# A change to a kernel

A Trainium2 kernel in Tile. Each change is traced through the code before it is run; then its result is given, and at the end why.

## The inputs

From the reference program:

~~~python
D_MODEL = 2048
BATCH = 1
SEQ = 512
DEPTH = 1
DEC_BATCH = 8
DEC_SEQ = 1
PAST_LEN = 4096
PAGE_SIZE = 128
MIX_WIDTH = D_MODEL
DN_WIDTH = MIX_WIDTH // 2
DN_HEADS = 8
DN_HEAD_DIM = DN_WIDTH // DN_HEADS
CONV_W = 4
CHUNK = 64
POOL_WIDTH = MIX_WIDTH - DN_WIDTH
POOL_WINDOWS = (2, 4, 8, 16)
N_POOL_GROUPS = len(POOL_WINDOWS)
POOL_GROUP = POOL_WIDTH // N_POOL_GROUPS
POOL_BUF = max(POOL_WINDOWS) - 1
D_FF = -(-8 * D_MODEL // (3 * 256)) * 256
IN_COLS = 4 * DN_WIDTH + 2 * DN_HEADS + POOL_WIDTH
EPS = 1e-6
kernel_name = "hymba_gdn_pool_decoder_step"
_drawn_inputs = setup_inputs
def setup_inputs(seed: int = 0) -> dict:
    key = jax.random.key(seed)
    ks = jax.random.split(key, 20)
    f32 = jnp.float32
    def nrm(k, shape, scale):
        return jax.random.normal(k, shape, f32) * scale
    x_prompt = nrm(ks[0], (BATCH, SEQ, D_MODEL), 1.0)
    x_sample = nrm(ks[1], (DEC_BATCH, DEC_SEQ, D_MODEL), 1.0)
    state_delta = nrm(ks[2], (DEPTH, DEC_BATCH, DN_HEADS, DN_HEAD_DIM, DN_HEAD_DIM), DN_HEAD_DIM ** -0.5)
    state_conv = nrm(ks[3], (DEPTH, DEC_BATCH, CONV_W - 1, 3 * DN_WIDTH), 1.0)
    state_pool = nrm(ks[4], (DEPTH, DEC_BATCH, POOL_BUF, POOL_WIDTH), 1.0)
    norm_mix = 1.0 + nrm(ks[5], (DEPTH, D_MODEL), 0.02)
    w_in = nrm(ks[6], (DEPTH, D_MODEL, IN_COLS), D_MODEL ** -0.5)
    conv_w = nrm(ks[7], (DEPTH, CONV_W, 3 * DN_WIDTH), CONV_W ** -0.5)
    a_log = jnp.log(jax.random.uniform(ks[8], (DEPTH, DN_HEADS), f32, 1.0, 16.0))
    dt = jnp.exp(jax.random.uniform(ks[9], (DEPTH, DN_HEADS), f32, math.log(1e-3), math.log(1e-1)))
    dt_bias = dt + jnp.log(-jnp.expm1(-dt))
    dn_norm = 1.0 + nrm(ks[10], (DEPTH, DN_HEAD_DIM), 0.02)
    w_pool = nrm(ks[11], (DEPTH, N_POOL_GROUPS, POOL_GROUP, POOL_GROUP), POOL_GROUP ** -0.5)
    pool_scale = 1.0 + nrm(ks[12], (DEPTH, POOL_WIDTH), 0.1)
    w_out = nrm(ks[13], (DEPTH, MIX_WIDTH, D_MODEL), (2 * DEPTH * MIX_WIDTH) ** -0.5)
    norm_ffn = 1.0 + nrm(ks[14], (DEPTH, D_MODEL), 0.02)
    w_gate_up = nrm(ks[15], (DEPTH, D_MODEL, 2 * D_FF), D_MODEL ** -0.5)
    w_down = nrm(ks[16], (DEPTH, D_FF, D_MODEL), (2 * DEPTH * D_FF) ** -0.5)
    norm_final = 1.0 + nrm(ks[17], (D_MODEL,), 0.02)
    return {"x_prompt": x_prompt, "x_sample": x_sample,
            "state_delta": state_delta, "state_conv": state_conv, "state_pool": state_pool,
            "norm_mix": norm_mix, "w_in": w_in, "conv_w": conv_w, "a_log": a_log,
            "dt_bias": dt_bias, "dn_norm": dn_norm, "w_pool": w_pool, "pool_scale": pool_scale,
            "w_out": w_out, "norm_ffn": norm_ffn, "w_gate_up": w_gate_up, "w_down": w_down,
            "norm_final": norm_final}
def setup_inputs(seed=0):
    import zlib
    import numpy as np
    out = dict(_drawn_inputs(seed))
    spreads = {}
    factors = {'dn_norm': 8.0, 'norm_ffn': 5.457, 'norm_final': 2.816}
    for name, (base, spread) in spreads.items():
        noise = np.random.default_rng([zlib.crc32(name.encode()), seed]).standard_normal(out[name].shape)
        drawn = base * np.exp(spread * noise) if base else spread * noise
        out[name] = __import__('jax').numpy.asarray(drawn.astype(out[name].dtype))
    for name, factor in factors.items():
        out[name] = (out[name] * factor).astype(out[name].dtype)
    return out
~~~

## The kernel

This version passes the check below. Parts that the changes do not touch are left out, as marked.

~~~python
from contextlib import ExitStack
import concourse.bass as bass
import concourse.tile as tile
from concourse import mybir
from concourse._compat import with_exitstack
from concourse.masks import make_identity
F32 = mybir.dt.float32
F32R = mybir.dt.float32r
I32 = mybir.dt.int32
AF = mybir.ActivationFunctionType
ALU = mybir.AluOpType
AX = mybir.AxisListType
PSUM = bass.MemoryType.PSUM
DRAM = bass.MemoryType.DRAM
P = 128
D = 2048
KT = D // P
NB = 8
SEQ = 512
NTOK = NB + SEQ
H = 8
NCH = 4
FF = 5632
FT = FF // P
EPS = 1e-6
POOLBUF = 15
CHUNKS = ((0, 264), (264, 520))
HALF = NTOK // 2
FP = FT // 2
SIZES = (7, 7, 8)
HG = 8
BUFS = {
# ... lines 33 to 35 left out
SKEW = 3
AHEAD = 2000
class Weave:
    def __init__(self):
        self.tracks, self.wait, self.now = ([], []), [0, 0], 0
    def add(self, task, track=0, delay=0):
        self.tracks[track].append((task, self.now + delay))
    def step(self):
        self.now += 1
        for i, tasks in enumerate(self.tracks):
            self.wait[i] -= 1
            while tasks and self.wait[i] <= 0 and self.now >= tasks[0][1]:
                n = next(tasks[0][0], None)
                if n is None:
                    tasks.pop(0)
                else:
                    self.wait[i] = n
    def finish(self, track):
        while self.tracks[track]:
            self.step()
@with_exitstack
def decoder_kernel(ctx, tc, x_prompt, x_sample, state_delta, state_conv, state_pool, norm_mix, w_in,
# ... lines 58 to 61 left out
    te, act, dve, pool, sp = nc.tensor, nc.scalar, nc.vector, nc.gpsimd, nc.sync
    const = ctx.enter_context(tc.tile_pool(name="const", bufs=1))
    dram = ctx.enter_context(tc.tile_pool(name="dram", bufs=1, space=DRAM))
    ps_mm = ctx.enter_context(tc.tile_pool(name="ps_mm", bufs=3, space=PSUM))
    ps_dn = ctx.enter_context(tc.tile_pool(name="ps_dn", bufs=5, space=PSUM))
    wpl = ctx.enter_context(tc.tile_pool(name="wpl", bufs=3))
    xs_ = ExitStack()
    xpl = xs_.enter_context(tc.tile_pool(name="xpl", bufs=1))
    mpl = ctx.enter_context(tc.tile_pool(name="mpl", bufs=1, side="right"))
    c1s = ExitStack()
    c1 = c1s.enter_context(tc.tile_pool(name="c1", bufs=1, side="right"))
    def pst():
        return ps_dn.tile([P, 512], F32, tag="dn", name="dn")
    ident = const.tile([P, P], F32, name="ident")
    make_identity(nc, ident)
    ones = const.tile([P, P], F32, name="ones")
    pool.memset(ones, 1.0)
    triu = c1.tile([P, P], F32, name="triu")
    pool.affine_select(out=triu, in_=ones, compare_op=ALU.is_ge, fill=0.0, base=0,
                       pattern=[[1, P]], channel_multiplier=-1)
    stril = c1.tile([P, P], F32, name="stril")
    pool.affine_select(out=stril, in_=ones, compare_op=ALU.is_gt, fill=0.0, base=0,
                       pattern=[[-1, P]], channel_multiplier=1)
    mneg = c1.tile([P, P], F32, name="mneg")
# ... lines 86 to 88 left out
    striu = c1.tile([P, P], F32, name="striu")
    pool.affine_select(out=striu, in_=ones, compare_op=ALU.is_gt, fill=0.0, base=0,
                       pattern=[[1, P]], channel_multiplier=-1)
    i32 = c1.tile([P, 32], F32, name="i32")
    s32 = c1.tile([P, 32], F32, name="s32")
# ... lines 94 to 97 left out
    mhalf = const.tile([P, 8], F32, name="mhalf")
    pool.memset(mhalf, -0.5)
    epst = const.tile([P, 1], F32, name="epst")
    pool.memset(epst, EPS)
    xh = xpl.tile([P, KT, NTOK], F32R, name="xh")
    xl = xpl.tile([P, KT, NTOK], F32R, name="xl")
    mixa = mpl.tile([P, 8, NTOK], F32, name="mixa")
    mixb = mpl.tile([P, 8, NTOK], F32, name="mixb")
    mix = [mixa[:, k, :] for k in range(8)] + [mixb[:, k, :] for k in range(8)]
    xhk = [xh[:, k, :] for k in range(KT)]
    xlk = [xl[:, k, :] for k in range(KT)]
    xs_d = dram.tile([KT, P, NTOK], F32, name="xs_d")
    h_d = dram.tile([KT, P, NTOK], F32, name="h_d")
    a_d = dram.tile([FP, P, 8, HALF], F32, name="a_d")
    weave = Weave()
    def granule(view, k0, n, mcols, parts=None):
        raw = wpl.tile([P, HG * P], F32, tag="raw", name="raw")
        hi = wpl.tile([P, HG * P], F32R, tag="hi", name="hi")
        lo = wpl.tile([P, HG * P], F32R, tag="lo", name="lo")
        f = n * mcols
        def load():
            sp.dma_start(raw[:, :f].rearrange("p (k c) -> p k c", k=n), view[:, k0:k0 + n, :])
        def cut(eng):
            if eng is act:
                act.copy(hi[:, :f], raw[:, :f])
            else:
                dve.tensor_tensor(lo[:, :f], raw[:, :f], hi[:, :f].bitcast(F32), op=ALU.subtract)
# ... lines 125 to 131 left out
        return (hi[:, :f].rearrange("p (k c) -> p k c", k=n),
                lo[:, :f].rearrange("p (k c) -> p k c", k=n))
    def weights(view, K, parts=None):
        ng = -(-K // HG)
        sizes = [K // ng + (1 if i < K % ng else 0) for i in range(ng)]
        out = []
        k0 = 0
        for n in sizes:
            hi, lo = granule(view, k0, n, P, parts)
            for j in range(n):
                out.append((hi[:, j, :], lo[:, j, :]))
            k0 += n
        return out
    def accumulators():
        return [ps_mm.tile([P, c1 - c0], F32, tag="mm", name="mm") for c0, c1 in CHUNKS]
    def step(acc, w, hi, lo, ci, k):
        c0, c1 = CHUNKS[ci]
        wh, wl = w[k]
        te.matmul(acc[ci], wh, hi[k][:, c0:c1], start=(k == 0), stop=False)
        te.matmul(acc[ci], wh, lo[k][:, c0:c1], start=False, stop=False)
        te.matmul(acc[ci], wl, hi[k][:, c0:c1], start=False, stop=(k == len(w) - 1))
    def product(w, hi, lo, evict, acc=None, done=0, skew=SKEW):
        K = len(w)
        acc = acc or accumulators()
        def finish(ci):
            with tc.high_priority(offset=AHEAD):
                evict(ci, *CHUNKS[ci], acc[ci])
# ... lines 159 to 170 left out
    def split(hi, lo, src):
        act.copy(hi, src)
        dve.tensor_tensor(lo, src, hi.bitcast(F32), op=ALU.subtract)
    def part(hk, half, k0=0, k1=8):
        return (mixa, mixb)[hk][:, k0:k1, HALF * half:HALF * half + HALF]
    def subtract(dst, a, b, eng=dve):
        n = dst.shape[1]
        for r in (slice(0, n // 2), slice(n // 2, n)):
            eng.tensor_tensor(dst[:, r, :], a[:, r, :], b[:, r, :], op=ALU.subtract)
    def mixed(k0, k1):
        b11, t1, b21, b22 = (part(hk, half, k0, k1) for hk in range(2) for half in range(2))
        subtract(b22, b22, t1)
        subtract(b21, b21, b22)
        subtract(t1, b22, b11, pool)
    def pow_mhalf(out, src):
        n = src.shape[0]
        pool.tensor_tensor(out, src, mhalf[:n, :src.shape[1]], op=ALU.pow)
    def rsqrt_wide(r, v, t):
        act.activation(t, v, AF.Sqrt)
        dve.reciprocal(r, t)
        dve.tensor_tensor(t, v, r, op=ALU.mult)
        dve.tensor_tensor(t, t, r, op=ALU.mult)
        dve.tensor_scalar(t, t, -0.5, 1.5, op0=ALU.mult, op1=ALU.add)
        dve.tensor_tensor(r, r, t, op=ALU.mult)
    def win_view(c0):
        return w_in[0].rearrange("(k p) c -> p k c", p=P)[:, :, c0:c0 + P]
    prm = const.tile([P, 160], F32, name="prm")
    wba_raw = c1.tile([P, KT, 16], F32, name="wba_raw")
    wba = c1.tile([P, KT, 32], F32R, name="wba")
    adt = c1.tile([P, 2 * H], F32, name="adt")
    def cw(i, t):
        return prm[:, i * 24 + t:i * 24 + t + 1]
    def nmix(k):
        return prm[:, 96 + k:97 + k]
    def nffn(k):
        return prm[:, 112 + k:113 + k]
    def nfin(k):
        return prm[:, 128 + k:129 + k]
    def pscale(k):
        return prm[:, 144 + k:145 + k]
    dnw = prm[:, 152:153]
    with tc.tile_pool(name="ph0", bufs=2) as ph0, tc.high_priority(offset=10 * AHEAD), tc.manual_schedule():
        pr1 = ph0.tile([P, P], F32, name="pr1", bufs=1)
        pr2 = ph0.tile([32, P], F32, name="pr2", bufs=1)
        ss0 = ph0.tile([P, 10], F32, name="ss0", bufs=1)
        rs0 = ph0.tile([P, 8], F32, name="rs0", bufs=1)
        rb = ph0.tile([P, NTOK], F32, name="rb", bufs=1)
        sel = ph0.tile([P, NB], F32, name="sel", bufs=1)
        xts = [ph0.tile([P, D if ti else P], F32, name=f"xt{ti}", bufs=1) for ti in range(5)]
        def span(ti):
            return slice(NB + P * (ti - 1), NB + P * ti) if ti else slice(0, NB)
        def square_sums(ti, eng, cols=slice(0, D), j=0):
            src, out = xts[ti][:, cols], ss0[:, 2 * ti + j:2 * ti + j + 1]
            sq = ph0.tile([P, D], mybir.dt.bfloat16, name=f"sq{j}", bufs=1)[:, :src.shape[1]]
            if eng is act:
                act.activation(sq, src, AF.Square, accum_out=out)
            else:
                dve.scalar_tensor_tensor(sq, src, 1.0, src, op0=ALU.mult, op1=ALU.mult, accum_out=out)
        def roots(ti, parts=1):
            s, r = ss0[:, 2 * ti:2 * ti + 1], rs0[:, ti:ti + 1]
            if parts == 2:
                dve.tensor_tensor(s, s, ss0[:, 2 * ti + 1:2 * ti + 2], op=ALU.add)
            dve.tensor_scalar(s, s, 1.0 / D, EPS, op0=ALU.mult, op1=ALU.add)
            pow_mhalf(r, s)
        def spread(ti):
            dg = ph0.tile([P, P], F32, name="dg")
            dve.tensor_scalar(dg, ident, rs0[:, ti:ti + 1], None, op0=ALU.mult)
            pb = pst()
            te.matmul(pb[:, :P], ones, dg, start=True, stop=True)
            return pb
        def rows(ti, pb):
            dve.tensor_copy(rb[:, span(ti)], pb[:, :P])
        class Block:
            def __init__(self, ti, kg):
                self.ti, self.kg = ti, kg
                self.half = (mixa, mixb)[kg // 2]
                self.raw = self.half[:, 4 * (kg % 2):4 * (kg % 2) + 4, span(ti)]
                self.hi = xh[:, 4 * kg:4 * kg + 4, span(ti)]
                self.lo = xl[:, 4 * kg:4 * kg + 4, span(ti)]
            def turn(self):
                self.pt = pt = pst()
                for kk in range(4):
                    k = 4 * self.kg + kk
                    te.transpose(pt[:, kk * P:(kk + 1) * P], xts[self.ti][:, k * P:(k + 1) * P], ident)
            def fetch(self):
                act.copy(self.raw, self.pt.rearrange("p (k c) -> p k c", k=4))
            def norm(self):
                self.xm = ph0.tile([P, 4, P], F32, name="xm", bufs=4)
                for kk in range(4):
                    dve.scalar_tensor_tensor(self.xm[:, kk, :], self.raw[:, kk, :], nmix(4 * self.kg + kk),
                                             rb[:, span(self.ti)], op0=ALU.mult, op1=ALU.mult)
            def high(self):
                act.copy(self.hi, self.xm)
            def low(self, eng):
                eng.tensor_tensor(self.lo, self.xm, self.hi.bitcast(F32), op=ALU.subtract)
        def load_x(ti):
            sp.dma_start(xts[ti], x_prompt[0][P * (ti - 1):P * ti, :])
# ... lines 268 to 294 left out
        B = [Block(ti, kg) for ti in (1, 2) for kg in range(4)]
        B += [Block(ti, kg) for ti, kg in ((3, 0), (3, 1), (4, 0), (4, 1), (3, 2), (4, 2), (3, 3), (4, 3))]
        def first(ci, k0, k1):
            for k in range(k0, k1):
                step(acc_first, w_first, xhk, xlk, ci, k)
        def second(ci, k0, k1):
            for k in range(k0, k1):
                step(acc_second, w_second, xhk, xlk, ci, k)
        def spill(kg):
            half, r = (mixa, mixb)[kg // 2], slice(4 * (kg % 2), 4 * (kg % 2) + 4)
            sp.dma_start(xs_d[4 * kg:4 * kg + 4].rearrange("k p c -> p k c"), half[:, r, :])
# ... lines 306 to 319 left out
        sb = ph0.tile([P, P], F32, name="sb", bufs=1)
# ... lines 321 to 333 left out
        for half in range(2):
# ... lines 335 to 363 left out
        xms = ph0.tile([P, KT, NB], F32, name="xms", bufs=1)
        for half in range(2):
# ... lines 366 to 427 left out
        for kg in (2, 3, 0, 1):
# ... lines 429 to 435 left out
    HB = H * NB
    u_d = dram.tile([HB, P], F32, name="u_d")
    kns = const.tile([P, H, NB], F32, name="kns")
    sgb = const.tile([P, 2, H, NB], F32, name="sgb")
    with ExitStack() as p1:
        p1.enter_context(tc.manual_schedule(engines={mybir.EngineType.PE}))
        gt = p1.enter_context(tc.tile_pool(name="gt", bufs=1))
        d1 = p1.enter_context(tc.tile_pool(name="d1", bufs=1))
        def d1tile(tag, shape, name, dtype=F32):
            return d1.tile(shape, dtype, tag=tag, name=name, bufs=BUFS[tag])
        def scratch(*tags):
            width = {"nb": 1024, "u": 1024}
            tiles = [[d1tile(t, [P, width.get(t, SEQ)], "sc_" + t), 0] for t in tags]
            def take(n):
                for x in tiles:
                    if x[1] + n <= x[0].shape[1]:
                        x[1] += n
                        return x[0][:, x[1] - n:x[1]]
                raise ValueError(n)
            return take
        gcs = gt.tile([P, NCH, H], F32, name="gcs")
        negc = gt.tile([P, NCH, H], F32, name="negc")
        edec = gt.tile([P, NCH, H], F32, name="edec")
        egl = gt.tile([P, NCH, H], F32, name="egl")
        btok = gt.tile([P, 5, H], F32, name="btok")
        gcr_d = dram.tile([H, SEQ], F32, name="gcr_d")
# ... lines 462 to 542 left out
        scv = gt.tile([P, 24, NB], F32, name="scv")
        spv = gt.tile([P, NB, 8], F32, name="spv")
        ccs = gt.tile([P, NB, 24], F32, name="ccs")
        ccp = gt.tile([P, 3, 24], F32, name="ccp")
        pcs = gt.tile([P, NB, 8], F32, name="pcs")
        pcp = gt.tile([P, POOLBUF, 8], F32, name="pcp")
        kqs = gt.tile([P, H, NB, 2], F32, name="kqs")
        vsm = gt.tile([P, H, NB], F32, name="vsm")
        rcnt = gt.tile([P, 4, 16], F32, name="rcnt")
# ... lines 552 to 567 left out
        def turned(dst, pieces):
            for r0, tiles in pieces:
                pt = pst()
                n = 0
                for t in tiles:
                    m = t.shape[0]
                    te.transpose(pt[:, n:n + m], t, ident[:m, :m])
                    n += m
                dve.tensor_copy(dst[:, r0:r0 + n], pt[:, :n])
                yield 1
# ... lines 578 to 612 left out
        for i in range(2):
            ut = gt.tile([P, 2, NCH, P], F32, name=f"utf{i}")
            pool.memset(ut, 0.0)
            utfs.append(ut)
        sck = gt.tile([P, H, 3, NCH], F32, name="sck")
        nd_d = dram.tile([H, 4, NCH, 32, 32], F32, name="nd_d")
        ud_d = dram.tile([H, 4, 2, NCH, 32, 32], F32, name="ud_d")
        def v3(a):
            return a.rearrange("p (c j) -> p c j", c=NCH)
        def bc3(a):
            return a.rearrange("p (c o) -> p c o", o=1).broadcast_to([P, NCH, P])
        def ck(c):
            return slice(P * c, P * (c + 1))
        def qkv_tile(sec, h, out, w=None, acc=None, done=0):
            t = sec * 8 + h
            ext = d1tile("ext", [P, 3 + SEQ], "ext")
            pool.memset(ext[:, 0:3], 0.0)
            def evict(ci, c0, c1, acc):
                if ci == 0:
                    act.copy(ext[:, 3:3 + 256], acc[:, NB:264])
                    act.copy(ccs[:, :, t], acc[:, 0:NB])
                else:
                    act.copy(ext[:, 3 + 256:3 + 512], acc)
# ... lines 636 to 646 left out
        def decay(h):
            gcb = d1tile("g3", [P, SEQ], "gcb")
            sp.dma_start(gcb, gcr_d[h:h + 1, :].broadcast_to([P, SEQ]))
            dm = d1tile("g3", [P, SEQ], "dm")
            for c in range(NCH):
                dve.scalar_tensor_tensor(dm[:, ck(c)], gcb[:, ck(c)], gcs[:, c, h:h + 1], mneg,
                                         op0=ALU.subtract, op1=ALU.min)
            act.activation(dm, dm, AF.Exp)
            return gcb, dm
        def squares(src, ss):
            junk = d1tile("junk", [P, P], "junk")
            for c in range(NCH):
                act.activation(junk, src[:, ck(c)], AF.Square, accum_out=ss[:, c:c + 1])
# ... lines 660 to 711 left out
        def delta(h, qT, vT):
# ... lines 713 to 760 left out
            S = None
            for c in range(NCH):
                if S is None:
                    R = vs[:, ck(c)]
                else:
# ... lines 766 to 770 left out
                    R = Rt
# ... lines 772 to 774 left out
                W = d1tile("W", [P, P], "W")
# ... lines 776 to 786 left out
                S = S2
# ... lines 788 to 800 left out
        def gate(h, on):
            otp = pst()
            for c in range(NCH):
                te.transpose(otp[:, ck(c)], on[:, ck(c)], ident)
            yield 1
            dve.scalar_tensor_tensor(mix[h][:, NB:NTOK], otp, dnw, mix[h][:, NB:NTOK], op0=ALU.mult, op1=ALU.mult)
# ... lines 807 to 834 left out
        def sample_product(h):
            pk = pst()
            for hf in range(2):
                s0 = d1tile("uu", [P, 4, P], "s0")
                sp.dma_start(s0, state_delta[0, 4 * hf:4 * hf + 4, h].rearrange("b k v -> k b v"))
                for j in range(4):
                    b = 4 * hf + j
                    te.matmul(pk[:, 2 * b:2 * b + 2], s0[:, j, :], kqs[:, h, b, :], start=True, stop=True)
                    yield 1
            dve.tensor_copy(smp["kq"][:, 16 * h:16 * h + 16], pk[:, 0:16])
# ... lines 845 to 892 left out
        def z_tile(h):
            w = weights(win_view(3072 + h * P), KT)
            def evict(ci, c0, c1, acc):
                act.activation(mix[h][:, c0:c1], acc, AF.Silu)
            product(w, xhk, xlk, evict)
        wpv = w_pool[0].rearrange("g (k p) c -> p g k c", p=P)
        def pool_tile(t, operands):
# ... lines 900 to 903 left out
            pool.memset(pe0[:, 0:15], 0.0)
            def evict(ci, c0, c1, acc):
                if ci == 0:
                    act.copy(pe0[:, 15:15 + 256], acc[:, NB:264])
                    act.copy(pcs[:, :, t], acc[:, 0:NB])
                else:
                    act.copy(pe0[:, 15 + 256:15 + 512], acc)
# ... lines 911 to 955 left out
        def qv_tiles(h):
            utf = utfs[h % 2].rearrange("p a c j -> p (a c) j")
            for q in range(4):
                r = slice(32 * q, 32 * q + 32)
                sp.dma_start(utf[r, :, r], ud_d[h, q].rearrange("a c s j -> s (a c) j"))
            qT = d1tile("s0", [P, SEQ], "qT")
            qkv_tile(0, h, qT)
            vT = d1tile("s2", [P, SEQ], "vT")
            qkv_tile(2, h, vT)
            weave.add(delta(h, qT, vT), 0, 1)
# ... lines 966 to 985 left out
        def operands(t):
            gi = t // 2
            if gi not in splits:
                tags = ("ext", "ext") if gi == 3 else (("aq", "vs"), ("qts", "xt_"))[gi % 2]
                dh = [d1tile(x, [P, NTOK], "dh", F32R) for x in tags]
                dl = [d1tile("kd", [P, NTOK], "dl", F32R) for _ in range(2)]
                splits[gi] = dh, dl
            return splits[gi][0][t % 2], splits[gi][1][t % 2]
# ... lines 994 to 1003 left out
        acc_out = [ps_mm.tile([P, HALF], F32, tag="mm", name="mm") for _ in range(3)]
        def step_out(i, half):
            k = order[i]
            (wh, wl), c = w[k], slice(HALF * half, HALF * half + HALF)
            acc = acc_out[2 if half else k // 8]
            start, stop = i == 0 or not half and i == 8, i == KT - 1 or not half and i == 7
            te.matmul(acc, wh, xhk[k][:, c], start=start, stop=False)
            te.matmul(acc, wh, xlk[k][:, c], start=False, stop=False)
            te.matmul(acc, wl, xhk[k][:, c], start=False, stop=stop)
# ... lines 1013 to 1025 left out
    def stacked(name, bufs=1, side="left"):
        stack = ExitStack()
        return stack, stack.enter_context(tc.tile_pool(name=name, bufs=bufs, side=side, reuse_waits="tile"))
    f12s, f12 = stacked("f12", side="right")
    def form_tiles(pool_, name):
        return tuple(pool_.tile([P, 8, HALF], F32R, name=name + x) for x in "hl")
    b11, b21 = form_tiles(f12, "b11"), form_tiles(f12, "b21")
    p2as, p2a = stacked("p2a", side="right")
    sqa = p2a.tile([P, NTOK], F32, name="sqa")
    rb2 = p2a.tile([P, NTOK], F32, name="rb2")
# ... lines 1036 to 1038 left out
    cm = p2.tile([P, 3, HALF], F32, name="cmo")
# ... lines 1040 to 1044 left out
    FORM = {"M1": ("A11", "B11"), "M2": ("A12", "B21"), "M3": ("S4", "B22"), "M4": ("A22", "T4"),
            "M5": ("S1", "T1"), "M6": ("S2", "T2"), "M7": ("S3", "T3")}
    FIRST = ("M1", "M2", "M4", "M7", "M6", "M5", "M3")
    STEADY = ("M1", "M4", "M7", "M6", "M5", "M2", "M3")
# ... lines 1049 to 1051 left out
    def load_raw(src, t=None):
        if t is None:
            t = wpl.tile([P, HG * P], F32, tag="raw", name="raw")
        t = t[:, :src.shape[1] * P]
        sp.dma_start(t.rearrange("p (k c) -> p k c", c=P), src)
        return t
    def cut_raw(raw, pool_=wpl):
        n = raw.shape[1]
        hi = pool_.tile([P, HG * P], F32R, tag="hi", name="hi")[:, :n]
        lo = pool_.tile([P, HG * P], F32R, tag="lo", name="lo")[:, :n]
        act.copy(hi, raw)
        dve.tensor_tensor(lo, raw, hi.bitcast(F32), op=ALU.subtract)
        return [x.rearrange("p (k c) -> p k c", c=P) for x in (hi, lo)]
    def passes(acc, w, form, start=True, stop=True, ks=None):
        (wh, wl), (xf, xg) = w, forms[form]
        for k in ks or range(wh.shape[1]):
            te.matmul(acc, wh[:, k, :], xf[:, k, :], start=start and k == 0, stop=False)
            te.matmul(acc, wh[:, k, :], xg[:, k, :], start=False, stop=False)
            te.matmul(acc, wl[:, k, :], xf[:, k, :], start=False, stop=stop and k == wh.shape[1] - 1)
    class Pair:
        def __init__(self, view, out):
            self.view, self.out, self.raw, self.w, self.bank, self.between = view, out, {}, {}, {}, {}
        def load(self, name, t=None):
            self.raw[name] = load_raw(self.view(int(name[1]) - 1, int(name[2]) - 1), t)
        def cut(self, name, pool_=wpl):
            self.w[name] = cut_raw(self.raw[name], pool_)
        def add(self, name):
            r = self.raw
            a, b, dst, op = {"S3": ("A11", "A21", "A21", ALU.subtract), "S2": ("A22", "S3", "A22", ALU.subtract),
                             "S1": ("S2", "A11", "A11", ALU.add), "S4": ("A12", "S2", "A12", ALU.subtract)}[name]
            r[name] = r[dst]
            dve.tensor_tensor(r[name], r[a], r[b], op=op)
        def multiply(self, n):
            self.bank[n] = pst()[:, :HALF]
            w, form = FORM[n]
            if n in self.between:
                passes(self.bank[n], self.w[w], form, stop=False, ks=range(4))
                self.between[n]()
                passes(self.bank[n], self.w[w], form, start=False, ks=range(4, self.w[w][0].shape[1]))
            else:
                passes(self.bank[n], self.w[w], form)
        def combine(self, n):
            m1, u2, u3 = (cm[:, q, :] for q in range(3))
            b = self.bank
            if n == "M1":
                act.copy(m1, b[n])
            elif n == "M6":
                dve.tensor_tensor(u2, m1, b[n], op=ALU.add)
                dve.tensor_tensor(u3, u2, b["M7"], op=ALU.add)
                self.out(1, 0, u3, b["M4"])
            elif n == "M5":
                self.out(1, 1, u3, b[n])
                dve.tensor_tensor(u2, u2, b[n], op=ALU.add)
            elif n == "M2":
                self.out(0, 0, m1, b[n])
            elif n == "M3":
                self.out(0, 1, u2, b[n])
        def plain(self, hook):
# ... lines 1110 to 1126 left out
            hook(3)
            self.out(0, 1, cm[:, 0, :], c[0])
            self.out(1, 0, cm[:, 1, :], b1)
            passes(c[1], w["A22"], "B22", start=False)
            hook(4)
            self.out(1, 1, cm[:, 1, :], c[1])
    def strassen(pairs, r21, hook, extra, order=FIRST):
        steps = [(q, n) for q in range(len(pairs)) for n in (order if q == len(pairs) - 1 else STEADY)]
        def block(i):
            return (pairs[steps[i][0]], FORM[steps[i][1]][0]) if i < len(steps) else (None, "")
        for i, (q, n) in enumerate(steps):
            j = i % 7
            hook(q, j)
            if q + 1 < len(pairs):
                swap = q + 2 == len(pairs) and order is FIRST
                name = {0: "A21", 2: "A11", 3: "A12" if swap else "A22", 4: "A22" if swap else "A12"}.get(j)
                if name:
                    pairs[q + 1].load(name, r21 if name == "A21" else None)
            (p, name), (p4, name4) = block(i + 3), block(i + 4)
            pool_ = extra if i % 4 == 0 else wpl
            if name4 in ("S1", "S2", "S3"):
                p4.add(name4)
            if name and name != "S4":
                p.cut(name, pool_)
            if name4 == "S4":
                p4.add(name4)
            pairs[q].multiply(n)
            pairs[q].combine(n)
            if name == "S4":
                p.cut(name, pool_)
    def gate_out(i, half, a, b):
        c = slice(HALF * half, HALF * half + HALF)
        dve.tensor_tensor(sg[:, i, c], a, b, op=ALU.add)
        act.activation(sg[:, i, c], sg[:, i, c], AF.Silu)
    def up_out(i, half, a, b):
        dve.tensor_tensor(quarters[:, 4 + 2 * i + half, :], a, b, op=ALU.add)
    def ffn_pair(fp, up):
        return Pair(lambda i, j: wgv[:, 8 * j:8 * j + 8, up * FF + (2 * fp + i) * P:up * FF + (2 * fp + i + 1) * P],
                    up_out if up else gate_out)
    gu = [ffn_pair(fp, up) for fp in range(FP) for up in range(2)]
    def gated(fp):
        dve.tensor_tensor(quarters[:, 0:4, :], quarters[:, 4:8, :],
                          sg.rearrange("p i (h c) -> p (i h) c", h=2), op=ALU.mult)
    def to_dram(fp):
        q = quarters
        pool.tensor_tensor(q[:, 4:8:2, :], q[:, 1:4:2, :], q[:, 0:2, :], op=ALU.subtract)
        pool.tensor_tensor(q[:, 5, :], q[:, 3, :], q[:, 4, :], op=ALU.subtract)
        pool.tensor_tensor(q[:, 7, :], q[:, 2, :], q[:, 5, :], op=ALU.subtract)
        pool.dma_start(a_d[fp], q)
    def sample_state(i):
        h, hf = divmod(i, 2)
        bs = slice(4 * hf, 4 * hf + 4)
        s0 = ssp.tile([P, 4, P], F32, tag="s0", name="s0")
        pool.dma_start(s0, state_delta[0, bs, h].rearrange("b k v -> k b v"))
        ub = ssp.tile([P, 4, P], F32, tag="ub", name="ub")
        r0 = h * NB + 4 * hf
        pool.dma_start(ub.rearrange("p b v -> p (b v)"),
                       u_d[r0:r0 + 4, :].rearrange("(o b) v -> o (b v)", o=1).broadcast_to([P, 4 * P]))
        yield
        kv = kns[:, h, bs].rearrange("p (b o) -> p b o", o=1).broadcast_to([P, 4, P])
        eg = sgb[:, 0, h, bs].rearrange("p (b o) -> p b o", o=1).broadcast_to([P, 4, P])
        pool.tensor_tensor(ub, ub, kv, op=ALU.mult)
        pool.tensor_tensor(s0, s0, eg, op=ALU.mult)
        pool.tensor_tensor(ub, ub, s0, op=ALU.add)
        pool.dma_start(nd_sample[0, bs, h].rearrange("b k v -> k b v"), ub)
        yield
    ctx.enter_context(tc.manual_schedule())
    def roots(half):
        pn = pst()
        for j, t0 in enumerate((0, P, HALF - P)):
            te.matmul(pn[:, 2 * j:2 * j + 2], sqa[:, HALF * half + t0:HALF * half + t0 + P], ones[:, 0:2],
                      start=True, stop=True)
        sv = p2a.tile([P, 3], F32, tag="sv", name="sv")
        rv = p2a.tile([P, 3], F32, tag="rv", name="rv")
        dve.tensor_scalar(sv, pn[:, 0:6].rearrange("p (j o) -> p j o", o=2)[:, :, 0], 1.0 / D, EPS,
                          op0=ALU.mult, op1=ALU.add)
        pow_mhalf(rv, sv)
        return rv
    def diagonals(rv):
        dg = p2a.tile([P, HALF], F32, tag="dg", name="dg", bufs=1)
        for j, (t0, n) in enumerate(((0, P), (P, P), (2 * P, HALF - 2 * P))):
            dve.tensor_scalar(dg[:, t0:t0 + n], ident[:, P - n:P], rv[:, j:j + 1], None, op0=ALU.mult)
        return dg
    def spread(half, dg):
        pb = pst()[:, :HALF]
        te.matmul(pb, ones, dg, start=True, stop=True)
        act.copy(rb2[:, HALF * half:HALF * half + HALF], pb)
    def weighted(half):
        for k in (6, 7):
            x = part(1, half)[:, k, :]
            act.activation(x, x, AF.Copy, scale=nffn(8 + k))
    def normed(hk, half, k0, k1, eng=dve):
        x, rb = part(hk, half, k0, k1), rb2[:, HALF * half:HALF * half + HALF]
        eng.tensor_tensor(x, x, rb.rearrange("p (o c) -> p o c", o=1).broadcast_to([P, k1 - k0, HALF]), op=ALU.mult)
    def mix_t1(k0, k1, eng=dve):
        x = part(0, 0, k0, k1)
        eng.tensor_tensor(x, part(0, 1, k0, k1), x, op=ALU.subtract)
    def cut_form(name, src, k0=0, k1=8):
        hi, lo = forms[name]
        cuts = [slice(k, k + 2) for k in range(k0, k1, 2)]
        for r in cuts:
            act.copy(hi[:, r, :], src[:, r, :])
        for r in cuts:
            dve.tensor_tensor(lo[:, r, :], src[:, r, :], hi[:, r, :].bitcast(F32), op=ALU.subtract)
    clock, ready, weigh = [0], [], []
    def out_pair(m0):
        def out(i, half, a, b):
            x = mix[m0 + i][:, HALF * half:HALF * half + HALF]
            dve.tensor_tensor(x, x, a, op=ALU.add)
            dve.tensor_tensor(x, x, b, op=ALU.add)
            if half:
                ready.append((m0 + i, clock[0]))
        return Pair(lambda i, j: wov[:, 8 * j:8 * j + 8, (m0 + i) * P:(m0 + i + 1) * P], out)
    def squares_out(now=False):
        while ready and (now or ready[0][1] + 1 < clock[0]):
            m, _ = ready.pop(0)
            sq = p2.tile([P, NTOK], F32, tag="sq", name="sq")
            act.activation(sq, mix[m], AF.Square)
            pool.dma_start(h_d[m], mix[m])
            (dve if now else pool).tensor_tensor(sqa, sqa, sq, op=ALU.add)
            weigh.append((m, clock[0] + 3))
        while weigh and (now or weigh[0][1] <= clock[0]):
            m, _ = weigh.pop(0)
            act.activation(mix[m], mix[m], AF.Copy, scale=nffn(m))
    PAIRS = (10, 12, 0, 2, 4, 6)
# ... lines 1252 to 1254 left out
    xr = p2.tile([P, NTOK], F32, name="xr")
# ... lines 1256 to 1261 left out
    for k0 in (0, 6):
# ... lines 1263 to 1267 left out
    def add9(*parts):
        for x, c in parts:
            dve.tensor_tensor(mix[9][:, halves[c]], mix[9][:, halves[c]], acc9[x], op=ALU.add)
# ... lines 1271 to 1281 left out
    for half, c in enumerate(halves):
# ... lines 1283 to 1295 left out
    ready.append((9, 2))
    def between(q, j):
        clock[0] += 1
        squares_out()
# ... lines 1300 to 1322 left out
    def add_to(i, half, acc):
        x = mix[KT - 2 + i][:, HALF * half:HALF * half + HALF]
        dve.tensor_tensor(x, x, acc, op=ALU.add)
    def finish(i, half, acc):
        c = slice(HALF * half, HALF * half + HALF)
        add_to(i, half, acc)
        sq = p2.tile([P, NTOK], F32, tag="sq", name="sq")[:, c]
        act.activation(sq, mix[KT - 2 + i][:, c], AF.Square)
        dve.tensor_tensor(sqa[:, c], sqa[:, c], sq, op=ALU.add)
        act.dma_start(h_d[KT - 2 + i][:, c], mix[KT - 2 + i][:, c])
    for half in range(2):
# ... lines 1334 to 1340 left out
    rv = roots(0)
# ... lines 1342 to 1364 left out
    cm = cmp_.tile([P, 3, HALF], F32, name="cm")
    sg = cmp_.tile([P, 2, NTOK], F32, name="sg")
# ... lines 1367 to 1371 left out
    t4h = fl.tile([P, 8, HALF], F32R, name="T4h")
# ... lines 1373 to 1375 left out
    rv = roots(1)
# ... lines 1377 to 1418 left out
    forms["T4"] = (t4h, fll.tile([P, 8, HALF], F32R, name="T4l"))
# ... lines 1420 to 1436 left out
    QUARTER = ("B11", "B12", "B21", "B22", "T1", "T2", "T3", "T4")
    wdq = w_down[0].rearrange("(q j p) c -> p q j c", j=2, p=P)
    stage, spare, staged = [], [], {}
    def fetch(name, part_):
        n = SIZES[part_]
        staged[name] = []
        for r in range(0, n, 2):
# ... lines 1444 to 1447 left out
            else:
                st = stage[-1][1].tile([P, NTOK], F32, tag="st", name="st", bufs=7)
# ... lines 1450 to 1452 left out
            staged[name].append((r, st))
    def fill(name, part_):
        if name not in staged:
            fetch(name, part_)
        hi, lo = forms[name]
        for r, st in staged.pop(name):
            k = st.shape[1]
            act.copy(hi[:, r:r + k, :], st)
            dve.tensor_tensor(lo[:, r:r + k, :], st, hi[:, r:r + k, :].bitcast(F32), op=ALU.subtract)
    adding = []
    def squares(now=False):
        if ready and (now or ready[0][3] < clock[0]):
            m, c0, c1, _ = ready.pop(0)
            x = mix[m][:, c0:c1]
            first = m == 2 * ORDER[0]
            sq = sq2 if first else wdp.tile([P, NTOK], F32, tag="sq", name="sq")
            act.activation(sq[:, c0:c1], x, AF.Square)
            act.activation(x, x, AF.Copy, scale=nfin(m))
            if not first:
                adding.append((sq[:, c0:c1], sq2[:, c0:c1]))
    def add_up(eng=pool):
        while adding:
            sq, total = adding.pop(0)
            eng.tensor_tensor(total, total, sq, op=ALU.add)
    def down_pair(part_, mp):
        q0, q1 = sum(SIZES[:part_]), sum(SIZES[:part_ + 1])
        def out(i, half, a, b):
            m, c0 = 2 * mp + i, HALF * half
            x = mix[m][:, c0:c0 + HALF]
            dve.tensor_tensor(x, x, a, op=ALU.add)
            dve.tensor_tensor(x, x, b, op=ALU.add)
            if part_ == len(SIZES) - 1:
                if mp == ORDER[-1]:
                    ready.append((m, c0, c0 + HALF, clock[0]))
                elif half:
                    ready.append((m, 0, NTOK, clock[0]))
        return Pair(lambda i, j: wdq[:, q0:q1, j, (2 * mp + i) * P:(2 * mp + i + 1) * P], out)
    ORDER = (3, 2, 5, 6, 7, 4, 0, 1)
    dps = [[down_pair(part_, mp) for mp in ORDER] for part_ in range(len(SIZES))]
    r21s = fb[:, 0:HG * P], sg.rearrange("p i c -> p (i c)")[:, 0:HG * P]
    TAIL = {0: ("+A21",), 2: ("+A11",), 3: ("+A12",), 4: ("+A22",), 5: ("A11",), 6: ("A21",)}
    LAST = {0: ("+A11", "+A21", "+A12", "T3"), 1: ("+A22", "B11"), 2: ("A11",), 3: ("T1", "A21"), 4: ("A12", "B21", "<B22")}
    HEAD = {0: ("B22", "+A11", "+A22", "+A21"), 1: ("+A12",), 2: ("A11", "S3", "T2"), 3: ("A22",), 4: ("-S3", "S2")}
    def turn(events, p, r21, part_=0):
        for x in events:
            if x[0] == "+":
                p.load(x[1:], r21 if x == "+A21" else None)
            elif x[0] in "A-":
                p.cut(x.strip("-"))
            elif x[0] == "S":
                p.add(x)
            elif x[0] == "<":
                fetch(x[1:], part_)
            else:
                fill(x, part_)
    def run(pairs, r21, hook=None, order=FIRST, last=None):
        if stage:
            stage.pop()[0].close()
        def during(q, j):
            if hook:
                hook(q, j)
            if last and q == len(pairs) - 1:
                turn(TAIL.get(j, ()), last, r21)
        xcs, xcp = stacked("xc")
        strassen(pairs, r21, during, xcp, order)
        xcs.close()
        stage.append(stacked("st"))
    def cross(part_, last, done=None, then=None):
        r21, r21_ = r21s if part_ == 0 else r21s[1:] * 2
        last.cut("A12")
        fill("T4", part_)
        last.plain(lambda step: turn(LAST[step], dps[part_][0], r21, part_))
        if done:
            done()
        dps[part_][0].plain(lambda step: turn(HEAD[step], dps[part_][1], r21_, part_))
        if then:
            then()
    def hidden(q, j):
        if j == 1 and q % 2 == 0:
            gated(q // 2)
            to_dram(q // 2)
        if q % 2 == 1 and j in (0, 3) and q < 32:
            next(states[q // 2])
    NT, rv, fins, ots = NTOK // 5, {}, [], {}
    def token_roots(tiles):
        pn = pst()
        n = len(tiles)
        for j, t in enumerate(tiles):
            te.matmul(pn[:NT, 2 * j:2 * j + 2], sq2[:, NT * t:NT * t + NT], ones[:, 0:2], start=True, stop=True)
        sv = wdp.tile([P, 3], F32, tag="sv", name="sv", bufs=2)
        rv = wdp.tile([P, 3], F32, tag="rv", name="rv", bufs=2)
        dve.tensor_scalar(sv[:NT, :n], pn[:NT, 0:2 * n].rearrange("p (j o) -> p j o", o=2)[:, :, 0], 1.0 / D, EPS,
                          op0=ALU.mult, op1=ALU.add)
        pow_mhalf(rv[:NT, :n], sv[:NT, :n])
        return {t: rv[:NT, j:j + 1] for j, t in enumerate(tiles)}
    def tokens(t, r, kgs=range(4)):
        if t not in ots:
            ots[t] = fins[0][1].tile([P, D], F32, name=f"ot{t}")[:NT]
        ot = ots[t]
        for kg in kgs:
            pt = pst()[:NT]
            for kk in range(4):
                te.transpose(pt[:, kk * P:(kk + 1) * P], mix[4 * kg + kk][:, NT * t:NT * t + NT], ident)
            o = ot[:, 512 * kg:512 * (kg + 1)]
            if kg % 2 == 0:
                act.activation(o, pt, AF.Copy, scale=r)
            else:
                dve.tensor_scalar(o, pt, r, None, op0=ALU.mult)
                c = slice(512 * (kg - 1), 512 * (kg + 1))
                if t == 0:
                    sp.dma_start(y_sample.rearrange("b s d -> (b s) d")[:, c], ot[:NB, c])
                r0 = max(NT * t, NB)
                sp.dma_start(y_prompt[0][r0 - NB:NT * t + NT - NB, c], ot[r0 - NT * t:, c])
    def sums(q, j):
        add_up(pool if q < 6 else dve)
        squares(q == 6 and j > 4)
        clock[0] += 1
        if q == 6 and j == 5:
            squares(True)
            add_up(dve)
    sss, ssp = stacked("ss", 2, "right")
    states = [sample_state(i) for i in range(16)]
    run(gu[2:-1], r21s[0], hidden, STEADY, gu[-1])
    sss.close()
    for m in (6, 7):
        pool.dma_start(mix[m], h_d[m])
    cross(0, gu[-1], lambda: gated(FP - 1), lambda: to_dram(FP - 1))
    for mp in ORDER[1:]:
        for m in (2 * mp, 2 * mp + 1):
            pool.dma_start(mix[m], h_d[m])
    for part_ in range(1, len(SIZES)):
        run(dps[part_ - 1][1:-1], r21s[1], None, STEADY, dps[part_ - 1][-1])
        cross(part_, dps[part_ - 1][-1])
    stage.pop()[0].close()
    wds, wdp = stacked("wd", side="right")
    sq2 = wdp.tile([P, NTOK], F32, name="sq2")
    def first_half():
        squares(True)
        rv.update(token_roots((0, 1)))
        add_up(dve)
    dps[-1][-1].between["M3"] = first_half
    run(dps[-1][1:], r21s[1], sums)
    stage.pop()[0].close()
    for x in ("T4", "T3", "T2"):
        fls[x].close()
    fins.append(stacked("fin"))
    tokens(0, rv[0], (0, 1))
    squares(True)
    add_up(dve)
    tokens(0, rv[0], (2, 3))
    rv.update(token_roots((2, 3, 4)))
    for t in range(1, 5):
        tokens(t, rv[t])
    fins[0][0].close()
    for x in ("T1", "B22"):
        fls[x].close()
# ... lines 1609 to 1611 left out
_INS = ['x_prompt', 'x_sample', 'state_delta', 'state_conv', 'state_pool', 'norm_mix', 'w_in', 'conv_w',
        'a_log', 'dt_bias', 'dn_norm', 'w_pool', 'pool_scale', 'w_out', 'norm_ffn', 'w_gate_up', 'w_down',
        'norm_final']
_OUTS = [((1, 512, 2048), 'float32'), ((8, 1, 2048), 'float32'), ((1, 1, 8, 128, 128), 'float32'),
         ((1, 1, 3, 3072), 'float32'), ((1, 1, 15, 1024), 'float32'), ((1, 8, 8, 128, 128), 'float32'),
         ((1, 8, 3, 3072), 'float32'), ((1, 8, 15, 1024), 'float32')]
def kernel(**inputs):
# ... lines 1619 to 1625 left out
    for name in _INS:
        a = _np.ascontiguousarray(inputs[name])
        arrays[f"in_{name}_dram"] = a
        args.append(nc.dram_tensor(f"in_{name}_dram", a.shape, _mybir.dt.from_np(a.dtype), kind="ExternalInput").ap())
    for i, (shape, dtype) in enumerate(_OUTS):
        dt = _mybir.dt.from_np(_np.dtype(dtype))
        args.append(nc.dram_tensor(f"out_{i}_dram", shape, dt, kind="ExternalOutput").ap())
# ... lines 1633 to 1637 left out
~~~

## The check

Each version is built for the chip and then run in the instruction-level simulator with its race detector on. The run must end, and the outputs must be finite and agree with the reference within bounds. A version can fail by a data race, a semaphore race, a deadlock, NaN or inf, wrong values, a read of memory that it has not written, or a refusal by the build. The simulator fills memory that was never written with NaN and refuses most reads of bytes that still belong to an earlier tile. Tile gives a tile its slot at its first write; tiles of one tag take their slots in the order in which the code first writes them, while other ready work may be reordered; a deadlock over slots is found when the kernel is built.

## Change 1, to the kernel above

~~~diff
--- before.py
+++ after.py
@@ -1084,12 +1084,13 @@
         def multiply(self, n):
             self.bank[n] = pst()[:, :HALF]
             w, form = FORM[n]
-            if n in self.between:
-                passes(self.bank[n], self.w[w], form, stop=False, ks=range(4))
-                self.between[n]()
-                passes(self.bank[n], self.w[w], form, start=False, ks=range(4, self.w[w][0].shape[1]))
-            else:
-                passes(self.bank[n], self.w[w], form)
+            k0 = 0
+            for k, task in self.between.get(n, ()):
+                if k > k0:
+                    passes(self.bank[n], self.w[w], form, stop=False, ks=range(k0, k))
+                task()
+                k0 = k
+            passes(self.bank[n], self.w[w], form, ks=range(k0, self.w[w][0].shape[1]))
         def combine(self, n):
             m1, u2, u3 = (cm[:, q, :] for q in range(3))
             b = self.bank
@@ -1130,6 +1131,40 @@
             passes(c[1], w["A22"], "B22", start=False)
             hook(4)
             self.out(1, 1, cm[:, 1, :], c[1])
+    class LastPair(Pair):
+        def __init__(self, view, to, done):
+            super().__init__(view, None)
+            self.to, self.done = to, done
+        def combine(self, n):
+            m1, u2, u3 = (cm[:, q, :] for q in range(3))
+            p = self.bank[n]
+            def add(x, a, b=None):
+                dve.tensor_tensor(x, a, x if b is None else b, op=ALU.add)
+            if n == "M1":
+                act.copy(m1, p)
+                add(self.to(0, 0), m1)
+            elif n == "M2":
+                add(self.to(0, 0), p)
+                self.done(0, 0)
+            elif n == "M4":
+                add(self.to(1, 0), p)
+            elif n == "M7":
+                add(u3, p, m1)
+                add(self.to(1, 0), u3)
+            elif n == "M6":
+                add(self.to(1, 0), p)
+                self.done(1, 0)
+                add(u2, p, m1)
+                add(u3, p)
+                add(self.to(1, 1), u3)
+            elif n == "M5":
+                add(self.to(1, 1), p)
+                self.done(1, 1)
+                add(u2, p)
+                add(self.to(0, 1), u2)
+            elif n == "M3":
+                add(self.to(0, 1), p)
+                self.done(0, 1)
     def strassen(pairs, r21, hook, extra, order=FIRST):
         steps = [(q, n) for q in range(len(pairs)) for n in (order if q == len(pairs) - 1 else STEADY)]
         def block(i):
@@ -1470,23 +1505,32 @@
             act.activation(x, x, AF.Copy, scale=nfin(m))
             if not first:
                 adding.append((sq[:, c0:c1], sq2[:, c0:c1]))
-    def add_up(eng=pool):
+    def add_up(eng=dve):
         while adding:
             sq, total = adding.pop(0)
             eng.tensor_tensor(total, total, sq, op=ALU.add)
     def down_pair(part_, mp):
         q0, q1 = sum(SIZES[:part_]), sum(SIZES[:part_ + 1])
+        def view(i, j):
+            return wdq[:, q0:q1, j, (2 * mp + i) * P:(2 * mp + i + 1) * P]
+        def to(i, half):
+            return mix[2 * mp + i][:, HALF * half:HALF * half + HALF]
         def out(i, half, a, b):
-            m, c0 = 2 * mp + i, HALF * half
-            x = mix[m][:, c0:c0 + HALF]
+            x = to(i, half)
             dve.tensor_tensor(x, x, a, op=ALU.add)
             dve.tensor_tensor(x, x, b, op=ALU.add)
-            if part_ == len(SIZES) - 1:
-                if mp == ORDER[-1]:
-                    ready.append((m, c0, c0 + HALF, clock[0]))
-                elif half:
-                    ready.append((m, 0, NTOK, clock[0]))
-        return Pair(lambda i, j: wdq[:, q0:q1, j, (2 * mp + i) * P:(2 * mp + i + 1) * P], out)
+            if half and part_ == len(SIZES) - 1:
+                ready.append((2 * mp + i, 0, NTOK, clock[0]))
+        def done(i, half):
+            m, c = 2 * mp + i, slice(HALF * half, HALF * half + HALF)
+            add_up()
+            sq = wdp.tile([P, NTOK], F32, tag="sq", name="sq")[:, c]
+            act.activation(sq, mix[m][:, c], AF.Square)
+            act.activation(mix[m][:, c], mix[m][:, c], AF.Copy, scale=nfin(m))
+            dve.tensor_tensor(sq2[:, c], sq2[:, c], sq, op=ALU.add)
+        if part_ == len(SIZES) - 1 and mp == ORDER[-1]:
+            return LastPair(view, to, done)
+        return Pair(view, out)
     ORDER = (3, 2, 5, 6, 7, 4, 0, 1)
     dps = [[down_pair(part_, mp) for mp in ORDER] for part_ in range(len(SIZES))]
     r21s = fb[:, 0:HG * P], sg.rearrange("p i c -> p (i c)")[:, 0:HG * P]
@@ -1533,43 +1577,44 @@
             to_dram(q // 2)
         if q % 2 == 1 and j in (0, 3) and q < 32:
             next(states[q // 2])
-    NT, rv, fins, ots = NTOK // 5, {}, [], {}
+    TT = (0, 120, 248, 344, 440, NTOK)
+    rv, fins = {}, []
     def token_roots(tiles):
         pn = pst()
         n = len(tiles)
         for j, t in enumerate(tiles):
-            te.matmul(pn[:NT, 2 * j:2 * j + 2], sq2[:, NT * t:NT * t + NT], ones[:, 0:2], start=True, stop=True)
+            te.matmul(pn[:TT[t + 1] - TT[t], 2 * j:2 * j + 2], sq2[:, TT[t]:TT[t + 1]], ones[:, 0:2], start=True, stop=True)
         sv = wdp.tile([P, 3], F32, tag="sv", name="sv", bufs=2)
-        rv = wdp.tile([P, 3], F32, tag="rv", name="rv", bufs=2)
-        dve.tensor_scalar(sv[:NT, :n], pn[:NT, 0:2 * n].rearrange("p (j o) -> p j o", o=2)[:, :, 0], 1.0 / D, EPS,
-                          op0=ALU.mult, op1=ALU.add)
-        pow_mhalf(rv[:NT, :n], sv[:NT, :n])
-        return {t: rv[:NT, j:j + 1] for j, t in enumerate(tiles)}
-    def tokens(t, r, kgs=range(4)):
-        if t not in ots:
-            ots[t] = fins[0][1].tile([P, D], F32, name=f"ot{t}")[:NT]
-        ot = ots[t]
-        for kg in kgs:
-            pt = pst()[:NT]
-            for kk in range(4):
-                te.transpose(pt[:, kk * P:(kk + 1) * P], mix[4 * kg + kk][:, NT * t:NT * t + NT], ident)
-            o = ot[:, 512 * kg:512 * (kg + 1)]
-            if kg % 2 == 0:
-                act.activation(o, pt, AF.Copy, scale=r)
-            else:
-                dve.tensor_scalar(o, pt, r, None, op0=ALU.mult)
-                c = slice(512 * (kg - 1), 512 * (kg + 1))
-                if t == 0:
-                    sp.dma_start(y_sample.rearrange("b s d -> (b s) d")[:, c], ot[:NB, c])
-                r0 = max(NT * t, NB)
-                sp.dma_start(y_prompt[0][r0 - NB:NT * t + NT - NB, c], ot[r0 - NT * t:, c])
+        rs = wdp.tile([P, 3], F32, tag="rv", name="rv", bufs=2)
+        for j, t in enumerate(tiles):
+            r = slice(0, TT[t + 1] - TT[t])
+            dve.tensor_scalar(sv[r, j:j + 1], pn[r, 2 * j:2 * j + 1], 1.0 / D, EPS, op0=ALU.mult, op1=ALU.add)
+            rv[t] = rs[r, j:j + 1]
+        for j, t in enumerate(tiles):
+            r = slice(0, TT[t + 1] - TT[t])
+            pow_mhalf(rs[r, j:j + 1], sv[r, j:j + 1])
+    def tokens(t, pairs=((2, 3), (1, 0))):
+        n = TT[t + 1] - TT[t]
+        for pair in pairs:
+            ot = (fins[0][1] if fins else wpl).tile([P, HG * P], F32, tag="ot" if fins else "raw", name="ot")[:n]
+            for kg in pair:
+                pt = pst()[:n]
+                for kk in range(4):
+                    te.transpose(pt[:, kk * P:(kk + 1) * P], mix[4 * kg + kk][:, TT[t]:TT[t + 1]], ident)
+                o = ot[:, 512 * (kg % 2):512 * (kg % 2) + 512]
+                if kg % 2 == 0:
+                    act.activation(o, pt, AF.Copy, scale=rv[t])
+                else:
+                    dve.tensor_scalar(o, pt, rv[t], None, op0=ALU.mult)
+            c = slice(512 * min(pair), 512 * (max(pair) + 1))
+            if t == 0:
+                sp.dma_start(y_sample.rearrange("b s d -> (b s) d")[:, c], ot[:NB, :])
+            r0 = max(TT[t], NB)
+            sp.dma_start(y_prompt[0][r0 - NB:TT[t + 1] - NB, c], ot[r0 - TT[t]:, :])
     def sums(q, j):
         add_up(pool if q < 6 else dve)
-        squares(q == 6 and j > 4)
+        squares()
         clock[0] += 1
-        if q == 6 and j == 5:
-            squares(True)
-            add_up(dve)
     sss, ssp = stacked("ss", 2, "right")
     states = [sample_state(i) for i in range(16)]
     run(gu[2:-1], r21s[0], hidden, STEADY, gu[-1])
@@ -1586,23 +1631,19 @@
     stage.pop()[0].close()
     wds, wdp = stacked("wd", side="right")
     sq2 = wdp.tile([P, NTOK], F32, name="sq2")
-    def first_half():
-        squares(True)
-        rv.update(token_roots((0, 1)))
-        add_up(dve)
-    dps[-1][-1].between["M3"] = first_half
+    lastp = dps[-1][-1]
+    lastp.between["M5"] = [(6, lambda: token_roots((0, 1)))]
+    lastp.between["M3"] = [(0, lambda: tokens(0))]
     run(dps[-1][1:], r21s[1], sums)
     stage.pop()[0].close()
     for x in ("T4", "T3", "T2"):
         fls[x].close()
-    fins.append(stacked("fin"))
-    tokens(0, rv[0], (0, 1))
-    squares(True)
-    add_up(dve)
-    tokens(0, rv[0], (2, 3))
-    rv.update(token_roots((2, 3, 4)))
-    for t in range(1, 5):
-        tokens(t, rv[t])
+    fins.append(stacked("fin", 8))
+    tokens(1, ((2, 3),))
+    token_roots((2, 3, 4))
+    tokens(1, ((1, 0),))
+    for t in range(2, 5):
+        tokens(t)
     fins[0][0].close()
     for x in ("T1", "B22"):
         fls[x].close()
~~~

### Trace

1. Hunks in order.
- `multiply`: `between[n]` becomes a list of (k, task), and the passes are cut at each k.
- `LastPair`: a new `combine` over `cm`, PSUM tag "dn" and `mix[2]`, `mix[3]`.
- `add_up`: its default engine becomes `dve`.
- `down_pair`: the last part with mp = 1 returns `LastPair`; its `done` uses `wdp` tag "sq", `sq2` and `mix`.
- `TT` replaces `NT`; `token_roots` fills the dict `rv`; `tokens` writes half-width `ot` tiles in `wpl` tag "raw" or in "fin" tag "ot".
- `sums` no longer forces squares.
- The tail gets tasks in M5 at k = 6 and in M3 at k = 0, and "fin" has 8 buffers.

2. `multiply`. For the last part `SIZES[2]` = 8.
- M5: `ks=range(0, 6)` with `stop=False`, so k=0 starts the group. Then comes the task, then `range(6, 8)` with `start=True`. `passes` uses `start and k == 0`, so k=6 does not restart, and k=7 stops.
- M3: the entry is k=0, so `k > k0` is false and the task runs first. Then `range(0, 8)` starts and stops.
- A pair without tasks gets `range(0, 7)` or `range(0, 8)`. These are never empty, so `ks or range(...)` is harmless.
- The roots' matmuls go into their own `pst()` tile while M5 is open. The Trainium skill's page on PSUM says a first matmul clears bits only in its own bank, so M5's partial sum stays.

3. Could some unseen code set `between` on another pair as a bare function? The printed code sets only `lastp.between`. Parts of the output projection are left out and are not guessed at.

4. Algebra of `LastPair`, in FIRST order M1, M2, M4, M7, M6, M5, M3.
- (0,0) gets M1+M2.
- (1,0) gets M4, then u3 = M7+M1, then M6. The old code gave M1+M6+M7+M4, the same terms.
- At M6, u2 = M6+M1. `add(u3, p)` gives u3 = M6+M7+M1, which goes to (1,1); M5 follows. The old code gave u3+M5.
- At M5, u2 += M5 goes to (0,1); M3 follows. This matches too.
- m1 lives until M6 and nothing overwrites it. Every `add` has at most one PSUM input (`p`), and the other is `cm` or `mix`, so the operands are legal for the Vector engine.
- The local name `add` does not hide `p4.add(name4)`, which is a method lookup.

5. Is weighting ever applied before the last addition to a half? `done(0, 0)` follows M2, `done(1, 0)` follows M6's addition, `done(1, 1)` follows M5's and `done(0, 1)` follows M3's. Nothing adds to a half afterwards. Each half is squared before the `AF.Copy` with `nfin(m)`, in code order on one tile, and Tile tracks that write after read.

6. The single "sq" slot. `wdp` has bufs=1, and `squares` leaves its add pending in `adding`. If `done` took the slot with an add still unissued, the new write would wait for a reader placed after it.
- For q=5 (m=0 and m=1), STEADY appends m=1 at j=4 and m=0 at j=6, with the clock already raised by that hook.
- At q=6 j=0 the test `ready[0][3] < clock[0]` is false for m=0 by equality. At j=1 it is true, so m=0 is squared and an add is pending.
- In the same step M2 reaches `done(0, 0)`, whose second line is `add_up()`. That issues the add before the new tile, and the hazard closes there.
- Later hooks find `ready` empty, because `LastPair` appends nothing.

7. Was dropping the forced `squares(True)` safe? Two entries come from `dps[-1][0].plain`, with m=6 first because `out(0, 1, ...)` precedes `out(1, 1, ...)`. At q=0 j=0 the clocks are equal; j=1 pops m=6, which writes all of `sq2` (`first` is true), and j=2 pops m=7. Each later pair but the last adds two entries over seven hooks. The backlog is empty after q=6 j=1, so `sq2` has an initial writer and every full-width square.

8. `token_roots((0, 1))` inside M5 reads columns 0:120 and 120:248, all below `HALF` = 260. m=2 and m=3 contributed half 0 at M2 and M6, and the other m are in by step 7.
- `pn` rows are 120 and 128. Each column is read only over its own rows: `pn[r, 2 * j:2 * j + 1]`. A joint read would have met 8 unwritten rows in column 0; the per-tile loops avoid that for `sv` and `rs` too.
- `rv` inside the function is now the enclosing dict, as its local tile is named `rs`. Tags "sv" and "rv" have two buffers for two calls, so the first roots survive until `tokens(1)`.

9. `tokens(0)` inside M3 reads columns 0:120 of all sixteen `mix` rows.
- m=0 was weighted at q=6 j=1, m=2 at M2 and m=3 at M6. M5's writes go to columns 260:520, which are disjoint.
- `rv[0]` was written by `pow_mhalf` on the Pool engine one step earlier.

10. PSUM slots in M3. `self.bank["M3"] = pst()` is called before the four `pt` tiles but written after them. Does it hold one of five slots early? The slot comes at the first write, so no. M5's `pn` and bank are drained by Vector and Scalar instructions issued before `tokens(0)`, and each `pt` is drained by one copy. None of those copies waits for an M3 matmul, so no cycle forms.

11. "raw" slots. `ot` is [P, 1024] fp32, the same shape as raw, with 3 buffers. The last pair holds A11, A12 and A22 there, reused in place as S1, S4 and S2. `block(i + 3)` cuts S1 at j=2 and S4 after `combine` at j=3. M3 is j=6 and no pair follows to load, so both `ot` tiles find slots whose readers are already issued.

12. Output indices.
- Pair (2,3) fills 0:512 and 512:1024, with c = 1024:2048. Pair (1,0) fills 512:1024 first and then 0:512, with c = 0:1024.
- t=0: `ot[:8]` goes to the samples and `ot[8:120]` to prompt rows 0:112. t=1 gives 112:240, t=2 240:336, t=3 336:432 and t=4 432:512. Coverage is complete and the shapes agree.
- The widest transpose has 128 columns, which fits the array.

13. Tail and space. After `run`, `done(0, 1)` has completed `sq2`. `tokens(1, ((2, 3),))` uses half 0 only. `token_roots((2, 3, 4))` has sizes 96, 96 and 80, into six columns. "fin" holds 8 × 4 KiB = 32 KiB, against the former 5 × 8 KiB = 40 KiB, and takes exactly 8 `ot` tiles. `T1` and `B22` stay open until after the tokens. Lines 1609 to 1611 are left out and not guessed at.

14. Engine-order cycle? The Tensor engine waits at the roots for M6's `sq2` addition, which depends on M6, Scalar squares and earlier additions, not on M5. The Vector queue then has the roots' scalings before M5's combine, and those wait for the roots' matmuls alone. In M3 the Scalar copies wait for Pool's `pow`, which waits for those scalings. The chain runs one way.

15. Weighing. No fault was found. The riskiest new access is `done` taking the single "sq" slot while a deferred add is pending, and its leading `add_up()` closes it. Next is `tokens(0)` in "raw" slots before the run ends, closed by the S4 cut at j=3. The residue of doubt is in the left-out lines and slot behaviour. The forecast is a pass.

Verdict before the run: it passes the check (chance of passing: 88 in 100).

### Result

The version passed the check. It also gave the right result on a Trainium2 chip.

## Why change 1 passed

A near version deadlocked:

~~~text
DeadlockException: Deadlock detected!
Tile sq_25262 (needed by I-25263, InstActivation from kernel.py::1527) is waiting for a slot of tag 'sq' (without tag= or offset=, a tile's tag is its name) of pool 'wd' (bufs=1); all of that tag's slots are held by sq_25228.
If the tiles on a line above must be live at the same time, raise bufs= for their tag or give some of them another tag.
  line 1673, in kernel: with _tile.TileContext(nc) as tc:
~~~

From that version to this one:

~~~diff
--- before.py
+++ after.py
@@ -1524,4 +1524,5 @@
         def done(i, half):
             m, c = 2 * mp + i, slice(HALF * half, HALF * half + HALF)
+            add_up()
             sq = wdp.tile([P, NTOK], F32, tag="sq", name="sq")[:, c]
             act.activation(sq, mix[m][:, c], AF.Square)
~~~

The easiest place to break is the "sq" tag of `wdp`, which has one slot. `squares()` writes an "sq" tile and only appends its addition to `adding`; the reader is issued later, by `add_up`. At q=6, j=1 the hook pops m=0, whose entry dates from j=6 of q=5, so its addition is pending when M2 reaches `done(0, 0)`. There `add_up()` comes before `sq = wdp.tile([P, NTOK], F32, tag="sq", name="sq")[:, c]`, so the reader of the old tile is issued first and the slot comes free.

The near version lacks only that `add_up()`. Its build message says `sq_25262`, needed by an `InstActivation`, waits for tag 'sq' of pool 'wd' (bufs=1), held by `sq_25228`. The hunk puts the `Square` of `done` at line 1527, the line in the message, so the waiter is a tile of `done`, likely of `done(0, 0)`; the holder is likely m=0's tile, though the message names no m. The pending reader would be issued only after the tile that waits for its slot, and no order of the engines can undo that.

The rule comes from the message and the code: with one slot, a reader of a tile that is ordered behind work on the next tile of the tag can never run; here `done`'s own addition to `sq2` would come before the pending one, so the pending one must be issued before that addition. Later `done` calls add their own square at once and leave nothing pending.

The trace in hindsight. The forecast was right. Step 6 decided it: it found the m=0 addition pending at q=6, j=1 and closed it with the leading `add_up()`, the one line the near version lacks. Step 10 has one wrong detail, which does no harm: it has M5's `pn` and bank drained by Vector and Scalar instructions, while the printed code reads both with `dve` alone. The simulator pass settles there the doubts about the "raw" slots in step 11 and the unseen setter of `between` in step 3; the correct chip result is reported separately. Step 3 and the note in step 13 touch left-out lines and said so; step 7 used only the printed `out` calls of `plain`.

To carry over. When a change adds a second writer of a one-slot tag beside code that defers its reads in a list, check at each new write that the list was emptied first, counting hooks to see what is pending.
